# A change to a kernel

A Trainium2 kernel in raw Bass. Each change is traced through the code before it is run; then its result is given, and at the end why.

## The inputs

From the reference program:

~~~python
D_MODEL = 2048
BATCH = 1
SEQ = 256
DEPTH = 1
N_META = 16
MIX_WIDTH = D_MODEL
POOL_WIDTH = MIX_WIDTH // 2
CONV_WIDTH = MIX_WIDTH - POOL_WIDTH
POOL_WINDOWS = (2, 4, 8, 16)
N_POOL_GROUPS = len(POOL_WINDOWS)
POOL_GROUP_DIM = POOL_WIDTH // N_POOL_GROUPS
CONV_HEADS = 8
CONV_KSIZE = 31
IN_WIDTH = POOL_WIDTH + 2 * CONV_WIDTH
PEER_HEADS = 8
PEER_NKEYS = 128
PEER_EXPERTS = PEER_NKEYS * PEER_NKEYS
PEER_QDIM = 256
PEER_HALF = PEER_QDIM // 2
PEER_TOPK = 16
PEER_ROWS = 16
RMS_EPS = 1e-6
LN_EPS = 1e-5
kernel_name = "hymba_pool_conformer_peer_block"
_drawn_inputs = setup_inputs
def setup_inputs(seed: int = 0) -> dict:
    key = jax.random.key(seed)
    ks = jax.random.split(key, 20)
    f32 = jnp.float32
    D, L = D_MODEL, DEPTH
    def nrm(k, shape, scale):
        return jax.random.normal(k, shape, f32) * scale
    return {
        "x": nrm(ks[0], (BATCH, SEQ, D), 1.0),
        "meta_tokens": nrm(ks[1], (N_META, D), 1.0),
        "mix_norm_g": 1.0 + nrm(ks[2], (L, D), 0.02),
        "w_in": nrm(ks[3], (L, D, IN_WIDTH), D ** -0.5),
        "pool_w": nrm(ks[4], (L, N_POOL_GROUPS, POOL_GROUP_DIM, POOL_GROUP_DIM), POOL_GROUP_DIM ** -0.5),
        "pool_scale": 1.0 + nrm(ks[5], (L, POOL_WIDTH), 0.02),
        "conv_dw_w": nrm(ks[6], (L, CONV_KSIZE, CONV_WIDTH), CONV_KSIZE ** -0.5),
        "conv_dw_b": nrm(ks[7], (L, CONV_WIDTH), 0.02),
        "conv_ln_g": 1.0 + nrm(ks[8], (L, CONV_WIDTH), 0.02),
        "conv_ln_b": nrm(ks[9], (L, CONV_WIDTH), 0.02),
        "conv_pw_w": nrm(ks[10], (L, CONV_WIDTH, CONV_WIDTH), CONV_WIDTH ** -0.5),
        "conv_pw_b": nrm(ks[11], (L, CONV_WIDTH), 0.02),
        "w_out": nrm(ks[12], (L, MIX_WIDTH, D), MIX_WIDTH ** -0.5),
        "ffn_norm_g": 1.0 + nrm(ks[13], (L, D), 0.02),
        "peer_wq": nrm(ks[14], (L, D, PEER_HEADS * PEER_QDIM), D ** -0.5),
        "peer_keys": nrm(ks[15], (L, PEER_HEADS, 2, PEER_NKEYS, PEER_HALF), PEER_HALF ** -0.5),
        "peer_down": nrm(ks[16], (L, PEER_EXPERTS, D), D ** -0.5),
        "peer_up": nrm(ks[17], (L, PEER_EXPERTS, D), 0.5),
        "final_norm_g": 1.0 + nrm(ks[18], (D,), 0.02),
    }
def setup_inputs(seed=0):
    import zlib
    import numpy as np
    out = dict(_drawn_inputs(seed))
    spreads = {}
    factors = {}
    for name, (base, spread) in spreads.items():
        noise = np.random.default_rng([zlib.crc32(name.encode()), seed]).standard_normal(out[name].shape)
        drawn = base * np.exp(spread * noise) if base else spread * noise
        out[name] = __import__('jax').numpy.asarray(drawn.astype(out[name].dtype))
    for name, factor in factors.items():
        out[name] = (out[name] * factor).astype(out[name].dtype)
    return out
~~~

## The kernel

This version passes the check below. Parts that the changes do not touch are left out, as marked.

~~~python
from contextlib import ExitStack
import concourse.bass as bass
from concourse import mybir
P = 128
F32 = mybir.dt.float32
F32R = mybir.dt.float32r
BF16 = mybir.dt.bfloat16
U32 = mybir.dt.uint32
ALU = mybir.AluOpType
ACT = mybir.ActivationFunctionType
AX = mybir.AxisListType
D = 2048
KD = D // P
META, SEQ = 16, 256
T = META + SEQ
TT = SEQ // P
W = 1024
CT = W // P
TAPS = 31
PAD = TAPS - 1 - META
WINDOWS = (2, 4, 8, 16)
HEADS, TOPK, NKEYS = 8, 16, 128
SLOTS = HEADS * TOPK
RMS_EPS, LN_EPS = 1e-6, 1e-5
LOWEST = -3.4028235e38
CHUNK = 1024
PROJ_TILES = 3 * CT
C_CONV = 4 * CT
C_PROJ = 2 * PROJ_TILES
C_PW = CT
C_POOL = 2
C_OUT = 2 * KD
C_WQ = 2 * KD
FRONT = C_PROJ + C_PW + C_POOL + C_OUT + C_WQ
RAW = 4
PIECE = CHUNK // 2
SPLIT = 8
Q_PW = 2 * (C_PROJ - C_CONV)
Q_POOL = Q_PW + 2 * C_PW
Q_OUT = Q_POOL + 2 * C_POOL
Q_WQ = Q_OUT + 2 * C_OUT
Q_DOWN = Q_WQ + 2 * C_WQ
PIECES_WQ = 2 * C_WQ
UP0 = FRONT + 2 * NKEYS
HALF = NKEYS // 2
TOK = 4
PARTS = 3
PLAIN_TILES = 32
ROUTE_TILE = 24
CONV_OPS = TAPS + 1
RANK_OPS = 32
RANK_READ = (6, 16)
TAIL_OPS = 19
STEPS = SEQ // TOK
WARM = 13
V_MIX, V_PS, V_DW, V_DB, V_LG, V_LB, V_PB, V_FFN = 0, 16, 24, 272, 280, 288, 296, 304
V_COLS = 320
def bass_hymba_peer_block(nc, hT_d, x_d, front_d, down_d, up_d, keys_d, vec_d, fg_d, out_d):
    spill_d = nc.dram_tensor("residual", (P, TT, D), F32, kind="Internal").ap()
    base = nc.sbuf_base + (-nc.sbuf_base) % 64
    top = [base]
    def at(name, shape, dt, offset):
        return nc.alloc_sbuf_tensor_at(name, shape, dt, offset=offset)
    def place(name, shape, dt):
        n = 2 if dt == BF16 else 4
        for s in shape[1:]:
            n *= s
        offset = top[0]
        top[0] += n + (-n) % 32
        return at(name, shape, dt, offset), offset
    gated, o_gated = place("gated", [P, NKEYS, SEQ], F32)
    raw, o_raw = place("raw", [P, RAW, CHUNK], F32)
    wh, _ = place("wh", [P, SPLIT, PIECE], F32R)
    wl, _ = place("wl", [P, SPLIT, PIECE], F32R)
    xh, o_xh = place("xh", [P, KD, SEQ], F32R)
    xl, o_xl = place("xl", [P, KD, SEQ], F32R)
# ... lines 77 to 82 left out
    small, _ = place("small", [P, 16], F32)
# ... lines 84 to 88 left out
    ident = at("ident", [P, P], F32, o_ah)
# ... lines 90 to 93 left out
    def early(name, shape, offset, dt=F32):
        return at(name, shape, dt, o_gated + offset)
# ... lines 96 to 112 left out
    res = early("res", [P, TT, D], 98304)
    rstd1 = early("rstd1", [P, T], 116864)
    rstd2 = early("rstd2", [P, SEQ], 118016)
    vec = early("vec", [P, V_COLS], 119040)
    ones = early("ones", [P, P], 120320)
    junk = early("junk", [P, D], 120832)
    xn = early("xn", [P, TT, D], 0)
# ... lines 120 to 134 left out
    res2 = at("res2", [P, TT, D], F32, o_xl)
    fg = at("fg", [P, D], F32, o_xh)
    junk2 = at("junk2", [P, D], F32, o_xh + 8192)
    outb = at("outb", [P, TT, D], F32, o_raw)
    ctx = ExitStack()
    ps = ctx.enter_context(nc.psum_tensor("ps", [P, 8, 512], F32))
    def sem(name):
        return ctx.enter_context(nc.semaphore(name))
    s_hT = [sem(f"hT_loaded{g}") for g in range(4)]
    s_raw = [sem(f"raw_loaded{s}") for s in range(RAW)]
    s_vec, s_x, s_keys, s_fg, s_res2 = sem("vec_loaded"), sem("x_loaded"), sem("keys_loaded"), sem("fg_loaded"), sem("res2_loaded")
    s_spill, s_out = sem("residual_spilled"), sem("out_stored")
    ones_ready, iota_ready, pad_ready, ident_ready = sem("ones_ready"), sem("iota_ready"), sem("pad_ready"), sem("ident_ready")
    front_used, wh_ready, wl_ready, wq_low_ready, piece_used = (
        sem("front_used"), sem("wh_ready"), sem("wl_ready"), sem("wq_low_ready"), sem("piece_used"))
# ... lines 150 to 161 left out
    ssq3, sum3, var3, std3, rs3, xn_ready = sem("ssq3"), sem("sum3"), sem("var3"), sem("std3"), sem("rs3"), sem("xn_ready")
    xT_ps, xh_ready, xl_ready = sem("xT_ps"), sem("xh_ready"), sem("xl_ready")
# ... lines 164 to 169 left out
    var4, std4, rs4, fin = sem("var4"), sem("std4"), sem("rs4"), sem("fin")
    block = ctx.enter_context(nc.Block())
    def chunk(table, index):
        return table[bass.ds(index, 1)].rearrange("a p f -> (a p) f")
    def loads(c):
        return 16 * (c // RAW + 1)
    def gated_tile(i):
        return gated[:, bass.ds(i, 1), :].rearrange("p a t -> p (a t)")
    def bcast(ap, count):
        return ap.rearrange("p (n o) -> p n o", o=1).broadcast_to((P, ap.shape[1], count))
    def raw_piece(q):
        c = C_CONV + q // 2
        return raw[:, c % RAW, q % 2 * PIECE:(q % 2 + 1) * PIECE]
    def low_piece(q):
        return wl[:, q % SPLIT, :], raw_piece(q), wh[:, q % SPLIT, :].bitcast(F32)
    @block.sync
    def _(sp):
        def load_tokens(g):
            sp.dma_start(hT[:, 4 * g:4 * g + 4, :], hT_d[:, 4 * g:4 * g + 4, :]).then_inc(s_hT[g], 16)
        load_tokens(0)
        sp.dma_start(vec[:], vec_d).then_inc(s_vec, 16)
        for c, groups in enumerate(((1, 2), (3,), (), ())):
            sp.dma_start(raw[:, c, :], chunk(front_d, c)).then_inc(s_raw[c], 16)
            for g in groups:
                load_tokens(g)
        with sp.Fori(1, C_CONV // RAW + 1) as it:
            for u in range(RAW):
                sp.wait_ge(front_used, it * RAW + (u + 1 - RAW))
                sp.dma_start(raw[:, u, :], chunk(front_d, it * RAW + u)).then_inc(s_raw[u], 16)
        sp.dma_start(res[:], x_d).then_inc(s_x, 16)
        def after_split(c, it=0):
            q = 2 * (c - RAW - C_CONV) + 2
            sp.wait_ge(wl_ready, it * (2 * RAW) + (q if q <= Q_WQ else q - PIECES_WQ))
        first = C_CONV + RAW
        with sp.Fori(0, (FRONT - C_WQ - first) // RAW) as it:
            for u in range(RAW):
                after_split(first + u, it)
                sp.dma_start(raw[:, u, :], chunk(front_d, it * RAW + (first + u))).then_inc(s_raw[u], 16)
        sp.wait_ge(piece_used, Q_OUT)
        sp.dma_start(keys[:], keys_d).then_inc(s_keys, 16)
        for c in range(first + (FRONT - C_WQ - first) // RAW * RAW, FRONT - C_WQ + RAW):
            after_split(c)
            sp.dma_start(raw[:, c % RAW, :], chunk(front_d, c)).then_inc(s_raw[c % RAW], 16)
        with sp.Fori(1, C_WQ // RAW) as it:
            for u in range(RAW):
                c = FRONT - C_WQ + u
                sp.wait_ge(wq_low_ready, it * (2 * RAW) + (2 * (u - RAW) + 2))
                sp.dma_start(raw[:, c % RAW, :], chunk(front_d, it * RAW + c)).then_inc(s_raw[c % RAW], 16)
        for u in range(RAW):
            sp.wait_ge(wq_low_ready, PIECES_WQ + 2 * (u - RAW) + 2)
            sp.dma_start(raw[:, (FRONT + u) % RAW, :], chunk(down_d, u)).then_inc(s_raw[(FRONT + u) % RAW], 16)
        for table, begin, skip in ((down_d, FRONT, 1), (up_d, UP0, 0)):
            with sp.Fori(skip, 2 * NKEYS // RAW) as it:
                for u in range(RAW):
                    after_split(begin + u + (RAW if skip else 0), it - 1 if skip else it)
                    slot = (begin + u) % RAW
                    sp.dma_start(raw[:, slot, :], chunk(table, it * RAW + u)).then_inc(s_raw[slot], 16)
        for t in range(TT):
            for half in range(2):
                sp.wait_ge(fin, 4 * t + 2 * half + 2)
                cols = slice(half * 1024, (half + 1) * 1024)
                sp.dma_start(out_d[t][:, cols], outb[:, t, cols]).then_inc(s_out, 16)
        sp.wait_ge(s_out, 16 * 2 * TT)
    @block.gpsimd
    def _(pool):
        nc.gpsimd.memset(ones[:], 1.0).then_inc(ones_ready, 1)
        nc.gpsimd.memset(glu[:, :, 0:PAD], 0.0).then_inc(pad_ready, 1)
        nc.gpsimd.iota(iota[:], [[1, P]], base=0, channel_multiplier=0,
                       allow_small_or_imprecise_dtypes=True).then_inc(iota_ready, 1)
        nc.gpsimd.iota(small[:, 0:1], [[0, 1]], base=0, channel_multiplier=1,
                       allow_small_or_imprecise_dtypes=True).then_inc(iota_ready, 1)
        for n, (a, b) in enumerate(((0, 4), (8, 12), (0, 8))):
            pool.wait_ge(*((sq_ready, 2 * n + 2) if n < 2 else (sq_added, 2)))
            nc.gpsimd.tensor_tensor(squares[:, a:a + 4, :], squares[:, a:a + 4, :], squares[:, b:b + 4, :],
                                    ALU.add).then_inc(sq_added, 1)
        for k in range(KD):
            pool.wait_ge(hnh_ready, k + 1)
            nc.gpsimd.tensor_tensor(hnl[:, k, :], hn[:, k, :], hnh[:, k, :].bitcast(F32), ALU.subtract).then_inc(hnl_ready, 1)
        step = 0
        for g, window in enumerate(WINDOWS):
            tiles = slice(2 * g, 2 * g + 2)
            pool.wait_ge(xp_ready, 2 * g + 2)
            if g == 0:
                pool.wait_ge(rs1, 1)
                pool.wait_ge(ssq1, 1)
            nc.gpsimd.tensor_tensor(xp[:, tiles, :], xp[:, tiles, :],
                                    rstd1[:].rearrange("p (a t) -> p a t", a=1).broadcast_to((P, 2, T)),
                                    ALU.mult).then_inc(pool_step, 1)
            step += 1
            pool.wait_ge(pool_step, step)
            src, span = xp, 1
            while span < window:
                dst = sum_b if src is sum_a else sum_a
                lo = 2 * span - 1
                nc.gpsimd.tensor_tensor(dst[:, tiles, lo:T], src[:, tiles, lo:T], src[:, tiles, lo - span:T - span],
                                        ALU.add).then_inc(pool_step, 1)
                step += 1
                pool.wait_ge(pool_step, step)
                src, span = dst, 2 * span
            dst = sum_b if src is sum_a else sum_a
            nc.gpsimd.tensor_scalar(dst[:, tiles, META:T], src[:, tiles, META:T], 1.0 / window, None,
                                    ALU.mult).then_inc(pool_step, 1)
            step += 1
            pool.wait_ge(pool_step, step)
            nc.gpsimd.tensor_tensor(pooled[:, tiles, :], dst[:, tiles, META:T], xp[:, tiles, META:T],
                                    ALU.subtract).then_inc(pooled_ready, 1)
        with pool.Fori(0, 2 * HEADS // 2) as it:
            for u in range(2):
                for part in range(4):
                    q = Q_WQ + 4 * u + part
                    pool.wait_ge(wh_ready, it * 8 + (q + 1))
                    nc.gpsimd.tensor_tensor(*low_piece(q), ALU.subtract).then_inc(wq_low_ready, 1)
    @block.scalar
    def _(act):
# ... lines 284 to 291 left out
        def glu_gate(c, u):
            act.wait_ge(gate_ready, c + 1)
            nc.scalar.activation(sig[:, u, :], sig[:, u, :], ACT.Sigmoid).then_inc(sig_ready, 1)
        def high(q, count, it=0):
            for n in range(q, q + count):
                c = C_CONV + n // 2
                if n % 2 == 0:
                    act.wait_ge(s_raw[c % RAW], it * 16 + loads(c))
                if n >= SPLIT:
                    act.wait_ge(piece_used, it * 8 + (n - SPLIT + 1))
                nc.scalar.activation(wh[:, n % SPLIT, :], raw_piece(n), ACT.Copy).then_inc(wh_ready, 1)
# ... lines 303 to 310 left out
        def keep_xp(n):
            act.wait_ge(piece_used, 4 * (n + 1))
            nc.scalar.activation(xp[:, n, :], ps[:, n % 4, 0:T], ACT.Copy).then_inc(xp_ready, 1)
# ... lines 314 to 353 left out
        for t in range(TT):
            act.wait_ge(res_ready, 2 * t + 2)
            nc.scalar.activation(junk[:, t * 1024:(t + 1) * 1024], res[:, t, 0:1024], ACT.Square,
                                 accum_out=small[:, 8 + 3 * t:9 + 3 * t]).then_inc(half_ssq, 1)
        with act.Fori(5, 2 * C_OUT // 8) as it:
            high(Q_OUT, 8, it)
        high(Q_WQ, 6)
        act.wait_ge(half_ssq, TT)
        nc.scalar.activation(small[:, 1:2], small[:, 0:1], ACT.Sqrt).then_inc(table_ready, 1)
        for w in range(2):
            for t in range(TT):
                n = 2 * w + t
                act.wait_ge(res_ready, 4 + n + 1)
                nc.scalar.activation(junk[:, n * 512:(n + 1) * 512], res[:, t, 1024 + w * 512:1536 + w * 512], ACT.Square,
                                     accum_out=small[:, 9 + 3 * t + w:10 + 3 * t + w]).then_inc(ssq3, 1)
        act.wait_ge(var3, 1)
        nc.scalar.activation(small[:, 2:4], small[:, 2:4], ACT.Sqrt).then_inc(std3, 1)
        high(Q_WQ + 6, 2)
        act.dma_start(spill_d, res[:]).then_inc(s_spill, 16)
        for k in range(KD):
            act.wait_ge(xT_ps, k + 1)
            nc.scalar.activation(xh[:, k, :], ps[:, k % 8, 0:SEQ], ACT.Copy,
                                 scale=vec[:, V_FFN + k:V_FFN + k + 1]).then_inc(xh_ready, 1)
        def query(n, u):
            act.wait_ge(piece_used, n * 4 + (Q_WQ + 4))
            nc.scalar.activation(qT[:, u, :], ps[:, u, 0:SEQ], ACT.Copy).then_inc(q_ready, 1)
        for u in range(2):
            query(u, u)
# ... lines 382 to 387 left out
        def gelu_into(out, i, u):
            act.wait_ge(piece_used, i * 4 + (Q_DOWN + 4))
            nc.scalar.activation(out, ps[:, u, 0:SEQ], ACT.Gelu).then_inc(gelu_ready, 1)
        act.wait_ge(s_spill, 16)
        def direct_tiles(lo, hi):
            with act.Fori(lo // 2, hi // 2) as it:
                for u in range(2):
                    gelu_into(gated_tile(it * 2 + u), it * 2 + u, u)
                    high(Q_DOWN + 8 + 4 * u, 4, it)
# ... lines 397 to 403 left out
        for r in range(2):
            nc.scalar.activation(slot_key[:, r, :], ps[:, 4 + r, 0:SEQ], ACT.Copy).then_inc(slot_ready, 1)
        nc.scalar.activation(slot_gate[:, 0, :], ps[:, 6, 0:SEQ], ACT.Copy).then_inc(slot_ready, 1)
        direct_tiles(ROUTE_TILE, HALF)
        for i in (HALF, HALF + 1):
            gelu_into(gelu[:, i % 2, :], i, i % 2)
            high(Q_DOWN + 8 + 4 * (i % 2), 4, HALF // 2)
        def high_gated(i, u):
            nc.scalar.activation(ah[:, u, :], gated_tile(i), ACT.Copy).then_inc(ah_ready, 1)
        with act.Fori(HALF // 2 + 1, NKEYS // 2 - 1) as it:
            for u in range(2):
# ... lines 415 to 419 left out
            act.wait_ge(tile_ready, i - HALF - 1)
            gelu_into(gelu[:, u, :], i, u)
            high(Q_DOWN + 4 * i + 8, 4)
            if u == 0:
                for n in range(2):
                    high_gated(HALF + n, n)
        act.dma_start(res2[:], spill_d).then_inc(s_res2, 16)
        act.dma_start(fg[:], fg_d).then_inc(s_fg, 16)
        act.wait_ge(tile_ready, NKEYS - HALF)
        act.wait_ge(g_read, 2 * STEPS)
        q_up = Q_DOWN + 4 * NKEYS
        for lo, hi, shift in ((0, HALF // 2 - 1, HALF), (HALF // 2 - 1, NKEYS // 2 - 1, -HALF)):
            with act.Fori(lo, hi) as it:
                for u in range(2):
                    high(q_up + 8 + 4 * u, 4, it)
                    high_gated(it * 2 + (u + 2 + shift), u)
        nc.scalar.activation(small[:, 1:2], small[:, 0:1], ACT.Sqrt).then_inc(table_ready, 1)
        for t in range(TT):
            for w in range(4):
                act.wait_ge(h3_ready, 4 * t + w + 1)
                if t:
                    act.wait_ge(ssq4, w + 1)
                nc.scalar.activation(junk2[:, w * 512:(w + 1) * 512],
                                     res2[:, t, w * 512:(w + 1) * 512], ACT.Square,
                                     accum_out=small[:, 8 + 4 * t + w:9 + 4 * t + w]).then_inc(ssq4, 1)
            act.wait_ge(var4, t + 1)
            nc.scalar.activation(small[:, 6 + t:7 + t], small[:, 6 + t:7 + t], ACT.Sqrt).then_inc(std4, 1)
    @block.tensor
    def _(pe):
# ... lines 449 to 452 left out
        m.then_inc(warm, 1)
        def proj_tile(it, u, first=False):
            for half in range(2):
                c = 2 * u + half
                pe.wait_ge(s_raw[c % RAW], it * 32 + loads(c))
                for k in range(8):
                    kk = 8 * half + k
                    if first:
                        pe.wait_ge(hn_ready, kk + 1)
                    m = matmul(ps[:, u, 0:T], raw[:, c % RAW, k * P:(k + 1) * P], hn[:, kk, :],
                               start=(kk == 0), stop=(kk == KD - 1))
                m.then_inc(front_used, 1)
# ... lines 465 to 476 left out
        def split_products(out, weights, high_x, low_x, start, stop, swap=False):
            slot, cols = weights
            w_h, w_l = wh[:, slot, cols], wl[:, slot, cols]
            for a, b, begin, end in ((w_h, high_x, start, False), (w_h, low_x, False, False), (w_l, high_x, False, stop)):
                m = matmul(out, b, a, start=begin, stop=end) if swap else matmul(out, a, b, start=begin, stop=end)
            return m
        def piece_ready(q, it=0):
            if Q_WQ <= q < Q_DOWN:
                pe.wait_ge(wq_low_ready, it * 8 + (q - Q_WQ + 1))
            else:
                pe.wait_ge(wl_ready, it * 8 + (q + 1 - (PIECES_WQ if q >= Q_DOWN else 0)))
        def block_cols(k):
            return slice(k * P, (k + 1) * P)
# ... lines 490 to 533 left out
        for g in range(len(WINDOWS)):
# ... lines 535 to 537 left out
            for d in range(2):
                m = 2 * g + d
                pe.wait_ge(yl_ready, CT + m - 3)
                for k in range(2):
                    last = split_products(ps[:, m % 4, 0:SEQ], (q % SPLIT, block_cols(2 * d + k)),
                                          pooled_h[:, 2 * g + k, :], pooled_l[:, 2 * g + k, :], k == 0, k == 1)
            last.then_inc(piece_used, 1)
        for half in range(2):
            for n in range(KD):
                k = (n + CT) % KD
                pe.wait_ge(yl_ready, n + 1 if half == 0 else KD)
                for w in range(2):
                    q = Q_OUT + 2 * (half * KD + n) + w
                    piece_ready(q)
                    for t in range(TT):
                        tok = slice(t * P, (t + 1) * P)
                        last = split_products(ps[:, 4 * (1 - half) + 2 * t + w, :], (q % SPLIT, slice(0, PIECE)),
                                              xh[:, k, tok], xl[:, k, tok], n == 0, n == KD - 1, swap=True)
                    last.then_inc(piece_used, 1)
        pe.wait_ge(ident_ready, 1)
        for k in range(KD):
            if k >= 8:
                pe.wait_ge(xl_ready, k - 7)
            for t in range(TT):
                pe.wait_ge(xn_ready, k // 4 * TT + t + 1)
                last = nc.tensor.transpose(ps[:, k % 8, t * P:(t + 1) * P], xn[:, t, k * P:(k + 1) * P], ident[:])
            last.then_inc(xT_ps, 1)
        def query(it, v, first=False):
            if not (first and v < 2):
                pe.wait_ge(q_ready, it * 4 + (v - 1))
            elif v == 0:
                pe.wait_ge(xl_ready, 10)
            for part in range(4):
                q = Q_WQ + 4 * v + part
                piece_ready(q, it * 2)
                for k in range(4):
                    kk = 4 * part + k
                    if first and v == 0:
                        pe.wait_ge(xl_ready, kk + 1)
                    m = split_products(ps[:, v % 2, 0:SEQ], (q % SPLIT, block_cols(k)), xh[:, kk, :], xl[:, kk, :],
                                       kk == 0, kk == KD - 1)
                m.then_inc(piece_used, 1)
        def scores(it, v, first=False):
            head, half = v // 2, v % 2
            pe.wait_ge(q_ready, it * 4 + (v + 1))
            if not first:
                pe.wait_ge(rank, it * (2 * RANK_OPS) + ((head - 2) * RANK_OPS + RANK_READ[half]))
            for t in range(TT):
                key = keys[:, bass.ds(it * 4 + v, 1), :].rearrange("p a n -> p (a n)")
                m = matmul(ps[:, 2 + v, t * P:(t + 1) * P], qT[:, half, t * P:(t + 1) * P], key, start=True, stop=True)
            m.then_inc(score_done, 1)
        query(0, 0, first=True)
        pe.wait_ge(s_keys, 16)
        for v in range(1, 4):
            query(0, v, first=True)
            scores(0, v - 1, first=True)
        def queries(it, first=False):
            query(it, 0)
            scores(it - 1, 3, first=first)
            for v in range(1, 4):
                query(it, v)
                scores(it, v - 1)
        queries(1, first=True)
        with pe.Fori(2, HEADS // 2) as it:
            queries(it)
        scores(HEADS // 2 - 1, 3)
        def down_tile(it, u, first=False, steps=()):
            if not first:
                pe.wait_ge(gelu_ready, it * 2 + (u - 1))
            for part in range(4):
                q = Q_DOWN + 4 * u + part
                piece_ready(q, it)
                for k in range(4):
                    kk = 4 * part + k
                    m = split_products(ps[:, u, 0:SEQ], (q % SPLIT, block_cols(k)), xh[:, kk, :], xl[:, kk, :],
                                       kk == 0, kk == KD - 1)
                m.then_inc(piece_used, 1)
                if part % 2 and part // 2 < len(steps):
                    gate_step(*steps[part // 2])
        def gate_step(s, slot, first=False):
            if not first:
                pe.wait_ge(g_read, s - 1)
            pe.wait_ge(onehot_ready, s + 1)
            for n, part in [(n, part) for n in range(TOK) for part in range(PARTS)]:
                m = matmul(ps[:, 2 + slot, n * HALF:(n + 1) * HALF], one_j[:, slot, :, n],
                           gate_i[:, slot, part, :, n], start=(part == 0), stop=(part == PARTS - 1))
            m.then_inc(g_done, 1)
# ... lines 625 to 647 left out
        def up_part(t, u, part, start=False, stop=False):
            tok = slice(t * P, (t + 1) * P)
            return split_products(ps[:, 4 * t + part, :], ((q_up + 4 * u + part) % SPLIT, slice(0, PIECE)), ah[:, u, tok],
                                  al[u][:, tok], start, stop, swap=True)
        def up_tile(it, u, start=False):
            pe.wait_ge(al_ready, it * 2 + (u + 1))
            for part in range(4):
                piece_ready(q_up + 4 * u + part, it)
                if start:
                    pe.wait_ge(*((gelu_ready, NKEYS - 1 + part) if part < 2 else (g_read, 2 * STEPS)))
                for t in range(TT):
                    m = up_part(t, u, part, start)
                m.then_inc(piece_used, 1)
# ... lines 661 to 674 left out
    def _(dve):
        v_ = nc.vector
# ... lines 677 to 688 left out
        dve.wait_ge(rs1, 1)
        def low(q, count=4, it=0):
            for n in range(q, q + count):
                dve.wait_ge(wh_ready, it * 8 + (n + 1))
                v_.tensor_tensor(*low_piece(n), ALU.subtract).then_inc(wl_ready, 1)
        def conv_tile(c, u, pieces=()):
            dve.wait_ge(front_used, c * 4 + 4)
            v_.tensor_tensor(sig[:, u, :], ps[:, 2 * u + 1, 0:T], rstd1[:], ALU.mult).then_inc(gate_ready, 1)
            value = glu[:, bass.ds(c, 1), PAD:PAD + T].rearrange("p a t -> p (a t)")
            v_.tensor_tensor(value, ps[:, 2 * u, 0:T], rstd1[:], ALU.mult).then_inc(value_ready, 1)
            dve.wait_ge(value_ready, c + 1)
            dve.wait_ge(sig_ready, c + 1)
            v_.tensor_tensor(value, value, sig[:, u, :], ALU.mult).then_inc(glu_ready, 1)
            dve.wait_ge(glu_ready, c + 1)
            acc = cv[:, bass.ds(c, 1), :].rearrange("p a t -> p (a t)")
            for j in range(TAPS):
                x = glu[:, bass.ds(c, 1), j:j + SEQ].rearrange("p a t -> p (a t)")
                w = vec[:, bass.ds(c * TAPS + (V_DW + j), 1)]
                if j in pieces:
                    low(pieces[j], 4)
                if j >= 2:
                    dve.wait_ge(tap_done, c * CONV_OPS + (j - 1))
                if j == 0:
                    ins = v_.tensor_scalar(acc, x, w, vec[:, bass.ds(c + V_DB, 1)], ALU.mult, ALU.add)
                elif j == 1:
                    ins = v_.tensor_scalar(odd[:], x, w, None, ALU.mult)
                else:
                    dst = odd[:] if j % 2 else acc
                    ins = v_.scalar_tensor_tensor(out=dst, in0=x, scalar=w, in1=dst, op0=ALU.mult, op1=ALU.add)
                ins.then_inc(tap_done, 1)
            dve.wait_ge(tap_done, c * CONV_OPS + TAPS)
            v_.tensor_tensor(acc, acc, odd[:], ALU.add).then_inc(tap_done, 1)
            dve.wait_ge(tap_done, c * CONV_OPS + CONV_OPS)
        dve.wait_ge(pad_ready, 1)
        with dve.Fori(0, CT // 2 - 1) as it:
            for u in range(2):
                conv_tile(it * 2 + u, u)
        conv_tile(CT - 2, 0, pieces={27: 0})
        conv_tile(CT - 1, 1, pieces={4: 4, 20: 8})
        low(12, 4)
        dve.wait_ge(mean_done, 1)
        mean = ps[:, 5:6, 0:SEQ].broadcast_to((P, CT, SEQ))
        v_.scalar_tensor_tensor(out=cv[:], in0=mean, scalar=-1.0 / W, in1=cv[:], op0=ALU.mult, op1=ALU.add).then_inc(xc_ready, 1)
        low(16, 8)
        dve.wait_ge(var_done, 1)
# ... lines 734 to 745 left out
        for m in range(CT):
            dve.wait_ge(yh_ready, m + 1)
            v_.scalar_tensor_tensor(out=xl[:, CT + m, :], in0=ps[:, m % 4, 0:SEQ], scalar=vec[:, V_PB + m:V_PB + m + 1],
                                    in1=xh[:, CT + m, :].bitcast(F32), op0=ALU.add, op1=ALU.subtract).then_inc(yl_ready, 1)
            low(Q_PW + 8 + 2 * m, 2)
            if m % 2:
# ... lines 752 to 755 left out
        for m in range(CT):
            dve.wait_ge(yh_ready, CT + m + 1)
            v_.scalar_tensor_tensor(out=xl[:, m, :], in0=ps[:, m % 4, 0:SEQ], scalar=vec[:, V_PS + m:V_PS + m + 1],
                                    in1=xh[:, m, :].bitcast(F32), op0=ALU.mult, op1=ALU.subtract).then_inc(yl_ready, 1)
        low(Q_OUT + 4, 4)
        with dve.Fori(1, 5) as it:
            low(Q_OUT, 8, it)
        dve.wait_ge(s_x, 16)
        def join(half, w, t):
            part = res[:, t, half * 1024 + w * 512:half * 1024 + w * 512 + 512]
            v_.tensor_tensor(part, part, ps[:, 4 * (1 - half) + 2 * t + w, :], ALU.add).then_inc(res_ready, 1)
        dve.wait_ge(piece_used, Q_OUT + 2 * KD)
        for t in range(TT):
            for w in range(2):
# ... lines 770 to 772 left out
        for w in range(2):
            dve.wait_ge(piece_used, Q_WQ - 1 + w)
            for t in range(TT):
                join(1, w, t)
        dve.wait_ge(ssq3, 2 * TT)
        dve.wait_ge(half_ssq, TT)
        v_.tensor_reduce(small[:, 2:4], small[:, 8:14].rearrange("p (t n) -> p t n", t=TT), AX.X, ALU.add).then_inc(sum3, 1)
        dve.wait_ge(sum3, 1)
        v_.tensor_scalar(small[:, 2:4], small[:, 2:4], 1.0 / D, RMS_EPS, ALU.mult, ALU.add).then_inc(var3, 1)
        dve.wait_ge(std3, 1)
        v_.reciprocal(small[:, 2:4], small[:, 2:4]).then_inc(rs3, 1)
        dve.wait_ge(rs3, 1)
        for w in range(4):
            for t in range(TT):
                v_.tensor_scalar(xn[:, t, w * 512:(w + 1) * 512], res[:, t, w * 512:(w + 1) * 512], small[:, 2 + t:3 + t], None,
                                 ALU.mult).then_inc(xn_ready, 1)
        for k in range(KD):
            dve.wait_ge(xh_ready, k + 1)
            v_.scalar_tensor_tensor(out=xl[:, k, :], in0=ps[:, k % 8, 0:SEQ], scalar=vec[:, V_FFN + k:V_FFN + k + 1],
                                    in1=xh[:, k, :].bitcast(F32), op0=ALU.mult, op1=ALU.subtract).then_inc(xl_ready, 1)
        done = [0]
        def ranked(ins):
            ins.then_inc(rank, 1)
            done[0] += 1
            if done[0] >= 2:
                dve.wait_ge(rank, done[0] - 1)
        def top16(values, indices, source, rest):
            for t in range(TT):
                ranked(v_.max(values(t)[:, 0:8], source(t)))
            for t in range(TT):
                ranked(v_.max_index(indices(t)[:, 0:8], values(t)[:, 0:8], source(t)))
            for t in range(TT):
                ranked(v_.match_replace(rest(t), values(t)[:, 0:8], source(t), LOWEST))
            for t in range(TT):
                ranked(v_.max(values(t)[:, 8:16], rest(t)))
            for t in range(TT):
                ranked(v_.max_index(indices(t)[:, 8:16], values(t)[:, 8:16], rest(t)))
        for h in range(HEADS):
            for half in range(2):
                if h == HEADS - 1:
                    low(Q_DOWN + 4 * half, 4)
                dve.wait_ge(score_done, 2 * h + half + 1)
                top16(lambda t: sv[:, t, h, half, :], lambda t: si_u[:, t, h, half, :],
                      lambda t: ps[:, 2 + h % 2 * 2 + half, t * P:(t + 1) * P], lambda t: left[:, t, :])
            for t in range(TT):
                first = bcast(sv[:, t, h, 0, :], TOPK)
                second = sv[:, t, h, 1:2, :].broadcast_to((P, TOPK, TOPK))
                ranked(v_.tensor_tensor(cand[:, t, :].rearrange("p (a b) -> p a b", a=TOPK), first, second, ALU.add))
            top16(lambda t: topv[:, t, h, :], lambda t: pos[:, t, h, :], lambda t: cand[:, t, :], lambda t: cand_left[:, t, :])
            assert done[0] == RANK_OPS * (h + 1)
        dve.wait_ge(rank, RANK_OPS * HEADS)
        def down_low(it, u, parts=range(4)):
            for part in parts:
                low(Q_DOWN + 4 * u + part, 1, it)
        steps = [0]
        def tailed(ins):
            ins.then_inc(tail, 1)
            steps[0] += 1
        flat = "p t h k -> p (t h k)"
        top = topv[:].rearrange("p t h k -> p (t h) k")
        exp_ = route[:, 2].rearrange("p t (h k) -> p (t h) k", h=HEADS)
        v_.tensor_tensor(exp_, top, top[:, :, 0:1].broadcast_to((P, TT * HEADS, TOPK)), ALU.subtract).then_inc(z_ready, 1)
        tailed(v_.tensor_copy(si[:].rearrange("p t h c k -> p (t h c k)"), si_u[:].rearrange("p t h c k -> p (t h c k)")))
        tailed(v_.tensor_scalar(pos_u[:, 0, :], pos[:].rearrange(flat), 4, None, ALU.logical_shift_right))
        tailed(v_.tensor_scalar(pos_u[:, 1, :], pos[:].rearrange(flat), TOPK - 1, None, ALU.bitwise_and))
        dve.wait_ge(tail, 3)
        tailed(v_.tensor_copy(pos_f[:], pos_u[:]))
        for u in range(2):
            down_low(1, u)
        dve.wait_ge(e_ready, 1)
        tailed(v_.tensor_reduce(norm[:, 0, :], exp_, AX.X, ALU.add))
        dve.wait_ge(tail, 5)
        tailed(v_.reciprocal(norm[:, 1, :], norm[:, 0, :]))
        dve.wait_ge(tail, 6)
        tailed(v_.tensor_tensor(exp_, exp_, bcast(norm[:, 1, :], TOPK), ALU.mult))
# ... lines 848 to 866 left out
        def plain(lo, hi):
            with dve.Fori(lo // 2, hi // 2) as it:
                for u in range(2):
                    down_low(it, u)
        def onehots(s, u, half, first=False):
            if not first:
                dve.wait_ge(g_done, s - 1)
            tok = bass.ds((s - (STEPS if half == 0 else 0)) * TOK, TOK)
            first_key, second_key = (slot_key[:, r:r + 1, tok] for r in range(2))
            v_.tensor_tensor(one_i[:, u], iota_tok[:, half * HALF:(half + 1) * HALF, :],
                             first_key.broadcast_to((P, HALF, TOK)), ALU.is_equal).then_inc(eq_ready, 1)
            v_.tensor_tensor(one_j[:, u], iota_tok[:], second_key.broadcast_to((P, P, TOK)), ALU.is_equal).then_inc(eq_ready, 1)
            dve.wait_ge(eq_ready, s * 2 + 2)
            v_.tensor_tensor(gate_i[:, u], one_i[:, u].rearrange("p (a i) t -> p a i t", a=1).broadcast_to((P, PARTS, HALF, TOK)),
                             slot_gate[:, :, tok].rearrange("p r (a t) -> p r a t", a=1).broadcast_to((P, PARTS, HALF, TOK)),
                             ALU.mult).then_inc(onehot_ready, 1)
        def take(s, u, half):
            dve.wait_ge(g_done, s + 1)
            dst = gated[:, half * HALF:(half + 1) * HALF, bass.ds((s - (STEPS if half == 0 else 0)) * TOK, TOK)]
            got = ps[:, 2 + u, 0:TOK * HALF].rearrange("p (t i) -> p i t", t=TOK)
            if half:
                v_.tensor_copy(dst, got).then_inc(g_read, 1)
            else:
                v_.tensor_tensor(dst, dst, got, ALU.mult).then_inc(g_read, 1)
        def meet(i, u):
            dve.wait_ge(gelu_ready, i + 1)
            v_.tensor_tensor(gated_tile(i), gated_tile(i), gelu[:, u, :], ALU.mult).then_inc(tile_ready, 1)
# ... lines 894 to 923 left out
        def low_gated(i, n, u):
            dve.wait_ge(ah_ready, n + 1)
            v_.tensor_tensor(al[u][:], gated_tile(i), ah[:, u, :].bitcast(F32), ALU.subtract).then_inc(al_ready, 1)
        def one_step_tile(it, u):
            down_low(it, u)
            onehots(it * 2 + u, u, 0)
            take(it * 2 + (u - 2), u, 0)
            meet(it * 2 + (u - 1), 1 - u)
# ... lines 932 to 945 left out
        for lo, hi, shift in ((0, HALF // 2 - 1, HALF), (HALF // 2 - 1, NKEYS // 2 - 1, -HALF)):
            with dve.Fori(lo, hi) as it:
                for u in range(2):
                    low(q_up + 8 + 4 * u, 4, it)
                    low_gated(it * 2 + (u + 2 + shift), it * 2 + (u + 2), u)
        dve.wait_ge(s_res2, 16)
        dve.wait_ge(s_fg, 16)
        for t in range(TT):
            for w in range(4):
                dve.wait_ge(quarter_done, 4 * t + w + 1)
                part = res2[:, t, w * 512:(w + 1) * 512]
                v_.tensor_tensor(part, part, ps[:, 4 * t + w, :], ALU.add).then_inc(h3_ready, 1)
            dve.wait_ge(ssq4, 4 * t + 4)
            mean = small[:, 6 + t:7 + t]
            v_.tensor_reduce(mean, small[:, 8 + 4 * t:12 + 4 * t], AX.X, ALU.add).then_inc(sum4, 1)
            dve.wait_ge(sum4, t + 1)
            v_.tensor_scalar(mean, mean, 1.0 / D, RMS_EPS, ALU.mult, ALU.add).then_inc(var4, 1)
            dve.wait_ge(std4, t + 1)
            v_.reciprocal(mean, mean).then_inc(rs4, 1)
            dve.wait_ge(rs4, t + 1)
            for w in range(4):
                cols = slice(w * 512, (w + 1) * 512)
                v_.scalar_tensor_tensor(out=outb[:, t, cols], in0=res2[:, t, cols], scalar=mean, in1=fg[:, cols],
                                        op0=ALU.mult, op1=ALU.mult).then_inc(fin, 1)
    ctx.close()
def kernel(**inputs):
    import numpy as np
    import concourse.bacc as bacc
    from concourse.bass_utils import run_bass_kernel_spmd
    a = {k: np.asarray(v) for k, v in inputs.items()}
    def columns(v, n):
        return v.reshape(n, P).T
    def stationary(w):
        rows, cols = w.shape
        w = w.reshape(rows // (8 * P), 8, P, cols // P, P).transpose(3, 0, 2, 1, 4)
        return w.reshape(-1, P, CHUNK)
    h = np.concatenate([a["meta_tokens"], a["x"][0]], axis=0)
    w_in = a["w_in"][0]
    conv = w_in[:, W:].reshape(D, 2, CT, P).transpose(0, 2, 1, 3).reshape(D, 2 * W)
    w_in = np.concatenate([conv, w_in[:, :W]], axis=1)
    pool_w = a["pool_w"][0].reshape(2, 2, 2, P, 2, P).transpose(0, 3, 1, 4, 2, 5).reshape(2, P, CHUNK)
    w_out = a["w_out"][0].reshape(2, CT, P, 2, CHUNK)[::-1].transpose(3, 0, 1, 2, 4).reshape(-1, P, CHUNK)
    front = np.concatenate([stationary(w_in), stationary(a["conv_pw_w"][0]), pool_w, w_out, stationary(a["peer_wq"][0])])
    assert front.shape[0] == FRONT
    dw = a["conv_dw_w"][0].reshape(TAPS, CT, P).transpose(2, 1, 0).reshape(P, CT * TAPS)
    vec = np.concatenate([
        columns(a["mix_norm_g"][0], KD), columns(a["pool_scale"][0], CT), dw, columns(a["conv_dw_b"][0], CT),
        columns(a["conv_ln_g"][0], CT), columns(a["conv_ln_b"][0], CT), columns(a["conv_pw_b"][0], CT),
        columns(a["ffn_norm_g"][0], KD)], axis=1)
    up = a["peer_up"][0].reshape(2, HALF, P, 2, CHUNK)[::-1].transpose(0, 1, 3, 2, 4).reshape(2 * NKEYS, P, CHUNK)
    arrays = {
        "hT": h.T.reshape(KD, P, T).transpose(1, 0, 2),
        "x": a["x"][0].reshape(TT, P, D).transpose(1, 0, 2),
        "front": front,
        "down": a["peer_down"][0].reshape(NKEYS, P, 2, 8, P).transpose(0, 2, 4, 3, 1).reshape(2 * NKEYS, P, CHUNK),
        "up": up,
        "keys": a["peer_keys"][0].transpose(3, 0, 1, 2).reshape(P, 2 * HEADS, NKEYS),
        "vec": vec,
        "fg": np.broadcast_to(a["final_norm_g"], (P, D)),
    }
    arrays = {f"in_{k}": np.ascontiguousarray(v) for k, v in arrays.items()}
    nc = bacc.Bacc("TRN2", target_bir_lowering=False, num_devices=1, dynamic_dma_scratch_size=1024)
    aps = [nc.dram_tensor(k, v.shape, mybir.dt.from_np(v.dtype), kind="ExternalInput").ap() for k, v in arrays.items()]
    out = nc.dram_tensor("out", (TT, P, D), F32, kind="ExternalOutput").ap()
    bass_hymba_peer_block(nc, *aps, out)
    r = run_bass_kernel_spmd(nc, [arrays], core_ids=[0])
    return r.results[0]["out"].reshape(1, SEQ, D)
~~~

## The check

Each version is built for the chip and then run in the instruction-level simulator with its race detector on. The run must end, and the outputs must be finite and agree with the reference within bounds. A version can fail by a data race, a semaphore race, a deadlock, NaN or inf, wrong values, a read of memory that it has not written, or a refusal by the build. The simulator fills memory that was never written with NaN and refuses most reads of bytes that still belong to an earlier tile.

## Change 1, to the kernel above

~~~diff
--- before.py
+++ after.py
@@ -192,11 +192,18 @@
             sp.dma_start(raw[:, c, :], chunk(front_d, c)).then_inc(s_raw[c], 16)
             for g in groups:
                 load_tokens(g)
-        with sp.Fori(1, C_CONV // RAW + 1) as it:
-            for u in range(RAW):
-                sp.wait_ge(front_used, it * RAW + (u + 1 - RAW))
-                sp.dma_start(raw[:, u, :], chunk(front_d, it * RAW + u)).then_inc(s_raw[u], 16)
-        sp.dma_start(res[:], x_d).then_inc(s_x, 16)
+        def load_rows(part):
+            cols = slice(part * 512, (part + 1) * 512)
+            sp.dma_start(res[:, :, cols], x_d[:, :, cols]).then_inc(s_x, 16)
+        load_rows(0)
+        for part in range(4):
+            lo = 1 + 2 * part
+            with sp.Fori(lo, lo + 2) as it:
+                for u in range(RAW):
+                    sp.wait_ge(front_used, it * RAW + (u + 1 - RAW))
+                    sp.dma_start(raw[:, u, :], chunk(front_d, it * RAW + u)).then_inc(s_raw[u], 16)
+            if part < 3:
+                load_rows(part + 1)
         def after_split(c, it=0):
             q = 2 * (c - RAW - C_CONV) + 2
             sp.wait_ge(wl_ready, it * (2 * RAW) + (q if q <= Q_WQ else q - PIECES_WQ))
@@ -225,11 +232,11 @@
                     slot = (begin + u) % RAW
                     sp.dma_start(raw[:, slot, :], chunk(table, it * RAW + u)).then_inc(s_raw[slot], 16)
         for t in range(TT):
-            for half in range(2):
-                sp.wait_ge(fin, 4 * t + 2 * half + 2)
-                cols = slice(half * 1024, (half + 1) * 1024)
+            for w in range(4):
+                sp.wait_ge(fin, 4 * t + w + 1)
+                cols = slice(w * 512, (w + 1) * 512)
                 sp.dma_start(out_d[t][:, cols], outb[:, t, cols]).then_inc(s_out, 16)
-        sp.wait_ge(s_out, 16 * 2 * TT)
+        sp.wait_ge(s_out, 16 * 4 * TT)
     @block.gpsimd
     def _(pool):
         nc.gpsimd.memset(ones[:], 1.0).then_inc(ones_ready, 1)
@@ -372,7 +379,7 @@
         act.dma_start(spill_d, res[:]).then_inc(s_spill, 16)
         for k in range(KD):
             act.wait_ge(xT_ps, k + 1)
-            nc.scalar.activation(xh[:, k, :], ps[:, k % 8, 0:SEQ], ACT.Copy,
+            nc.scalar.activation(xh[:, k, :], ps[:, 2 + k % 6, 0:SEQ], ACT.Copy,
                                  scale=vec[:, V_FFN + k:V_FFN + k + 1]).then_inc(xh_ready, 1)
         def query(n, u):
             act.wait_ge(piece_used, n * 4 + (Q_WQ + 4))
@@ -423,8 +430,6 @@
             if u == 0:
                 for n in range(2):
                     high_gated(HALF + n, n)
-        act.dma_start(res2[:], spill_d).then_inc(s_res2, 16)
-        act.dma_start(fg[:], fg_d).then_inc(s_fg, 16)
         act.wait_ge(tile_ready, NKEYS - HALF)
         act.wait_ge(g_read, 2 * STEPS)
         q_up = Q_DOWN + 4 * NKEYS
@@ -433,6 +438,9 @@
                 for u in range(2):
                     high(q_up + 8 + 4 * u, 4, it)
                     high_gated(it * 2 + (u + 2 + shift), u)
+            if shift > 0:
+                act.dma_start(res2[:], spill_d).then_inc(s_res2, 16)
+                act.dma_start(fg[:], fg_d).then_inc(s_fg, 16)
         nc.scalar.activation(small[:, 1:2], small[:, 0:1], ACT.Sqrt).then_inc(table_ready, 1)
         for t in range(TT):
             for w in range(4):
@@ -554,26 +562,14 @@
                         last = split_products(ps[:, 4 * (1 - half) + 2 * t + w, :], (q % SPLIT, slice(0, PIECE)),
                                               xh[:, k, tok], xl[:, k, tok], n == 0, n == KD - 1, swap=True)
                     last.then_inc(piece_used, 1)
-        pe.wait_ge(ident_ready, 1)
-        for k in range(KD):
-            if k >= 8:
-                pe.wait_ge(xl_ready, k - 7)
-            for t in range(TT):
-                pe.wait_ge(xn_ready, k // 4 * TT + t + 1)
-                last = nc.tensor.transpose(ps[:, k % 8, t * P:(t + 1) * P], xn[:, t, k * P:(k + 1) * P], ident[:])
-            last.then_inc(xT_ps, 1)
         def query(it, v, first=False):
-            if not (first and v < 2):
+            if not first:
                 pe.wait_ge(q_ready, it * 4 + (v - 1))
-            elif v == 0:
-                pe.wait_ge(xl_ready, 10)
             for part in range(4):
                 q = Q_WQ + 4 * v + part
                 piece_ready(q, it * 2)
                 for k in range(4):
                     kk = 4 * part + k
-                    if first and v == 0:
-                        pe.wait_ge(xl_ready, kk + 1)
                     m = split_products(ps[:, v % 2, 0:SEQ], (q % SPLIT, block_cols(k)), xh[:, kk, :], xl[:, kk, :],
                                        kk == 0, kk == KD - 1)
                 m.then_inc(piece_used, 1)
@@ -586,10 +582,27 @@
                 key = keys[:, bass.ds(it * 4 + v, 1), :].rearrange("p a n -> p (a n)")
                 m = matmul(ps[:, 2 + v, t * P:(t + 1) * P], qT[:, half, t * P:(t + 1) * P], key, start=True, stop=True)
             m.then_inc(score_done, 1)
-        query(0, 0, first=True)
+        pe.wait_ge(ident_ready, 1)
+        for k in range(KD + 6):
+            if k < KD:
+                if k >= 6:
+                    pe.wait_ge(xl_ready, k - 5)
+                for t in range(TT):
+                    pe.wait_ge(xn_ready, k // 4 * TT + t + 1)
+                    last = nc.tensor.transpose(ps[:, 2 + k % 6, t * P:(t + 1) * P], xn[:, t, k * P:(k + 1) * P], ident[:])
+                last.then_inc(xT_ps, 1)
+            kk = k - 6
+            if kk >= 0:
+                q = Q_WQ + kk // 4
+                piece_ready(q)
+                pe.wait_ge(xl_ready, kk + 1)
+                last = split_products(ps[:, 0, 0:SEQ], (q % SPLIT, block_cols(kk % 4)), xh[:, kk, :], xl[:, kk, :],
+                                      kk == 0, kk == KD - 1)
+                if kk % 4 == 3:
+                    last.then_inc(piece_used, 1)
         pe.wait_ge(s_keys, 16)
         for v in range(1, 4):
-            query(0, v, first=True)
+            query(0, v, first=(v == 1))
             scores(0, v - 1, first=True)
         def queries(it, first=False):
             query(it, 0)
@@ -705,7 +718,7 @@
                 x = glu[:, bass.ds(c, 1), j:j + SEQ].rearrange("p a t -> p (a t)")
                 w = vec[:, bass.ds(c * TAPS + (V_DW + j), 1)]
                 if j in pieces:
-                    low(pieces[j], 4)
+                    low(*pieces[j])
                 if j >= 2:
                     dve.wait_ge(tap_done, c * CONV_OPS + (j - 1))
                 if j == 0:
@@ -723,8 +736,8 @@
         with dve.Fori(0, CT // 2 - 1) as it:
             for u in range(2):
                 conv_tile(it * 2 + u, u)
-        conv_tile(CT - 2, 0, pieces={27: 0})
-        conv_tile(CT - 1, 1, pieces={4: 4, 20: 8})
+        conv_tile(CT - 2, 0, pieces={20: (0, 2), 27: (2, 2), 30: (4, 2)})
+        conv_tile(CT - 1, 1, pieces={4: (6, 2), 12: (8, 4)})
         low(12, 4)
         dve.wait_ge(mean_done, 1)
         mean = ps[:, 5:6, 0:SEQ].broadcast_to((P, CT, SEQ))
@@ -760,7 +773,7 @@
         low(Q_OUT + 4, 4)
         with dve.Fori(1, 5) as it:
             low(Q_OUT, 8, it)
-        dve.wait_ge(s_x, 16)
+        dve.wait_ge(s_x, 16 * 4)
         def join(half, w, t):
             part = res[:, t, half * 1024 + w * 512:half * 1024 + w * 512 + 512]
             v_.tensor_tensor(part, part, ps[:, 4 * (1 - half) + 2 * t + w, :], ALU.add).then_inc(res_ready, 1)
@@ -788,7 +801,7 @@
                                  ALU.mult).then_inc(xn_ready, 1)
         for k in range(KD):
             dve.wait_ge(xh_ready, k + 1)
-            v_.scalar_tensor_tensor(out=xl[:, k, :], in0=ps[:, k % 8, 0:SEQ], scalar=vec[:, V_FFN + k:V_FFN + k + 1],
+            v_.scalar_tensor_tensor(out=xl[:, k, :], in0=ps[:, 2 + k % 6, 0:SEQ], scalar=vec[:, V_FFN + k:V_FFN + k + 1],
                                     in1=xh[:, k, :].bitcast(F32), op0=ALU.mult, op1=ALU.subtract).then_inc(xl_ready, 1)
         done = [0]
         def ranked(ins):
@@ -818,6 +831,8 @@
                 first = bcast(sv[:, t, h, 0, :], TOPK)
                 second = sv[:, t, h, 1:2, :].broadcast_to((P, TOPK, TOPK))
                 ranked(v_.tensor_tensor(cand[:, t, :].rearrange("p (a b) -> p a b", a=TOPK), first, second, ALU.add))
+            if h == HEADS - 1:
+                low(Q_DOWN + 8, 4)
             top16(lambda t: topv[:, t, h, :], lambda t: pos[:, t, h, :], lambda t: cand[:, t, :], lambda t: cand_left[:, t, :])
             assert done[0] == RANK_OPS * (h + 1)
         dve.wait_ge(rank, RANK_OPS * HEADS)
@@ -831,14 +846,13 @@
         flat = "p t h k -> p (t h k)"
         top = topv[:].rearrange("p t h k -> p (t h) k")
         exp_ = route[:, 2].rearrange("p t (h k) -> p (t h) k", h=HEADS)
+        down_low(1, 1)
         v_.tensor_tensor(exp_, top, top[:, :, 0:1].broadcast_to((P, TT * HEADS, TOPK)), ALU.subtract).then_inc(z_ready, 1)
         tailed(v_.tensor_copy(si[:].rearrange("p t h c k -> p (t h c k)"), si_u[:].rearrange("p t h c k -> p (t h c k)")))
         tailed(v_.tensor_scalar(pos_u[:, 0, :], pos[:].rearrange(flat), 4, None, ALU.logical_shift_right))
         tailed(v_.tensor_scalar(pos_u[:, 1, :], pos[:].rearrange(flat), TOPK - 1, None, ALU.bitwise_and))
         dve.wait_ge(tail, 3)
         tailed(v_.tensor_copy(pos_f[:], pos_u[:]))
-        for u in range(2):
-            down_low(1, u)
         dve.wait_ge(e_ready, 1)
         tailed(v_.tensor_reduce(norm[:, 0, :], exp_, AX.X, ALU.add))
         dve.wait_ge(tail, 5)
@@ -950,11 +964,12 @@
                     low_gated(it * 2 + (u + 2 + shift), it * 2 + (u + 2), u)
         dve.wait_ge(s_res2, 16)
         dve.wait_ge(s_fg, 16)
-        for t in range(TT):
+        def join_experts(t):
             for w in range(4):
                 dve.wait_ge(quarter_done, 4 * t + w + 1)
                 part = res2[:, t, w * 512:(w + 1) * 512]
                 v_.tensor_tensor(part, part, ps[:, 4 * t + w, :], ALU.add).then_inc(h3_ready, 1)
+        def last_rstd(t):
             dve.wait_ge(ssq4, 4 * t + 4)
             mean = small[:, 6 + t:7 + t]
             v_.tensor_reduce(mean, small[:, 8 + 4 * t:12 + 4 * t], AX.X, ALU.add).then_inc(sum4, 1)
@@ -963,10 +978,18 @@
             dve.wait_ge(std4, t + 1)
             v_.reciprocal(mean, mean).then_inc(rs4, 1)
             dve.wait_ge(rs4, t + 1)
-            for w in range(4):
+        def normalise(t, quarters):
+            for w in quarters:
                 cols = slice(w * 512, (w + 1) * 512)
-                v_.scalar_tensor_tensor(out=outb[:, t, cols], in0=res2[:, t, cols], scalar=mean, in1=fg[:, cols],
+                v_.scalar_tensor_tensor(out=outb[:, t, cols], in0=res2[:, t, cols], scalar=small[:, 6 + t:7 + t], in1=fg[:, cols],
                                         op0=ALU.mult, op1=ALU.mult).then_inc(fin, 1)
+        join_experts(0)
+        last_rstd(0)
+        normalise(0, (0, 1))
+        join_experts(1)
+        normalise(0, (2, 3))
+        last_rstd(1)
+        normalise(1, range(4))
     ctx.close()
 def kernel(**inputs):
     import numpy as np
~~~

### Trace

1. The diff, hunk by hunk.
- sync: `x_d` is loaded in four column parts (`s_x` +16 each), between runs of the front loop; output goes in eight stores.
- scalar, xT phase: `xh` is copied from bank `2 + k % 6`, not `k % 8`. `res2`/`fg` loads move after the first up loop.
- tensor: transposes use banks 2 to 7; query 0 in bank 0 is interleaved six transposes behind; `query` loses its two first-case waits.
- vector: `pieces` carries (start, count); `s_x` wait becomes 64; `xl` reads bank `2 + k % 6`; `low(Q_DOWN + 8, 4)` and `down_low(1, 1)` come before `z_ready`; the tail is split into three functions.

2. Front loop trips. Parts 0 to 3 give `it` = 1-2, 3-4, 5-6, 7-8, the same eight trips as `Fori(1, 9)`. First wait: 1*4+1-4 = 1. Middle trip `it`=5, u=0: 17. Last: 8*4+4-4 = 32. Every slot wait is unchanged. `s_x` reaches 64 only when all four parts have landed, and the only printed wait is for 64, so no partial count is trusted even with several DMAs in flight.

3. Does the early row load hit a live buffer? `res` spans 98304 to 98304+16384 = 114688 within `gated`. Previously its load followed `front_used` >= 32; now `load_rows(0)` has no preceding wait. The printed neighbours `rstd1` (116864), `rstd2`, `vec`, `ones`, `junk` (120832 to 129024) and `xn` (0 to 16384) do not touch it. The offsets of `hT`, `squares`, `hn`, `glu`, `cv` are left out. No printed overlap exists, so this stays a risk, not a finding.

4. Transpose banks. k=0..5 write banks 2..7. k=6 rewrites bank 2 after `xl_ready` >= 1; the vector read of k=0 itself follows `xh_ready` >= 1, so both readers are done. k=15 uses bank 5, last used by k=9, and waits `xl_ready` >= 10. All three formulas agree on `2 + k % 6`. The earlier contents of banks 0..3 (half 1) are read by `join(1, w, t)`; `xn_ready` comes after `ssq3`, which needs every `res_ready`, so those reads are complete before k=0. Banks 4..7 were joined earlier on the vector queue.

5. Query 0. kk = k-6 runs 0..15 for k = 6..21. At k=6 the wait is `xl_ready` >= 1, with transposes 0..5 already issued; at k=15, `xl_ready` >= 10; at k=21, `xl_ready` >= 16, all sixteen transposes issued. No cycle. `piece_ready` asks `wq_low_ready` 1..4, and gpsimd produces these from `wh` pieces that scalar makes before its xT loop. `piece_used` grows at kk = 3, 7, 11, 15, four in total, as before. Does an interleaved transpose clear query 0's bits? Per the Trainium skill's PSUM page a zero region is one bank, and transposes never write bank 0.

6. Removed waits. `query(0, 1, first=True)` writes bank 1, whose last reader was `join(1, 1, 0)`, finished before `xn_ready`. v=2 and v=3 wait `q_ready` >= 1 and 2, as before. `scores(0, 0)` writes bank 2, last used by k=12; `xl_ready` >= 16 has passed. Banks 3, 4 and 5 hold k=13, 14 and 15, equally covered.

7. `xh`/`xl` overwritten while the output projection reads them? `xT_ps` increments only after the preceding matmuls in TensorE program order, and matmuls complete in that order, so all w_out products have read first.

8. Convolution pieces. Tile 6 takes pieces 0-1 at j=20, 2-3 at 27, 4-5 at 30; tile 7 takes 6-7 at 4, 8-11 at 12; then `low(12, 4)`. The sequence is gapless and `wl_ready` reaches 16. Does moving pieces 4-5 into tile 6 block? Their chunk 34 needs `front_used` >= 31, from PE's tile 7, which by the reuse of banks 2 and 3 needs tile 5's reads, already done. The remaining question is whether scalar makes piece 5 before `glu_gate` of tile 7, which would wait for `gate_ready` 8 from a later vector instruction. Scalar's order there is left out. Before, only pieces 0..3 had to precede. Moving 8-11 from j=20 to 12 adds no cross-engine event within the tile: `piece_used` 4 was already required at that tile.

9. Down pieces. The old order was `z_ready`, then pieces +8..+15, then `e_ready`. Now +8..+11 precede the final `top16` and +12..+15 precede `z_ready`. Scalar makes +8..+11 after `piece_used` Q_DOWN+4 and +12..+15 after Q_DOWN+8. The vector pieces +0..+7 are done within head 7, so PE can reach both counts. The new cycle would exist only if scalar waited for `z_ready` before those two tiles. Its exp code does not appear in the printed part; lines 397 to 403 follow the `direct_tiles` definition and could hold it. No printed line places that wait earlier. Piece order remains monotone, and the later `down_low` indices are untouched.

10. Reload of `res2` and `fg`. They now follow `act.wait_ge(tile_ready, NKEYS - HALF)` and the first up loop, which is later than before; the last down gelu already required all down `piece_used`, so PE is done with `xh`/`xl`. `res2` fills 16384 bytes of `xl`, `fg` 8192 of `xh`, and `junk2` starts at 8192. Vector waits both semaphores before reading. First tuple has shift 64, second -64, so each load is issued once.

11. Tail. Fin counts: `normalise(0, (0, 1))` gives 1-2, `(2, 3)` gives 3-4, t=1 gives 5-8; sync waits 1..8 in that order, then 128 = 16*8. Scalar at t=1 waits `h3_ready` 5..8, produced by `join_experts(1)` after `rs4` 1, which needs only scalar's t=0 work. `last_rstd(1)` waits `ssq4` 8. `small[:, 6]` is read for the quarters 2-3 while scalar writes columns 12..15, disjoint bytes. Scalar's next write to a mean is column 7, after `var4` 2. `outb` lies over `raw`; the last `raw` readers are scalar `high`, awaited through `wh_ready`, and vector's own `low`, covered by tensor's `wl_ready` waits ahead of `quarter_done`.

12. Weighing. No certain fault follows from the printed lines. The riskiest access in print is the query 0 accumulation beside transposes, closed by `pe.wait_ge(xl_ready, kk + 1)` and the bank split. Residual risks sit in unseen lines: scalar's order around `glu_gate` and exp (a deadlock), and an early buffer under `res` (a race). The forecast is a pass with moderate confidence.

Verdict before the run: it passes the check (chance of passing: 70 in 100).

### Result

The version passed the check.

## Why change 1 passed

A near version deadlocked:

~~~text
DeadlockException: Deadlock detected!
simulate(): machine quiescent with 34 timeline(s) still parked — deadlock:
  core 0 I-1021: parked on SemWait { wait: SyncWait { sync_type: semaphore, id: 159, ant_name: Some("res_ready"), wait_mode: sem_ge_imm, wait_value: Some(2), wait_reg: None }, receive_overhead_ns: 8 }
  core 0 I-2975: parked on SemWait { wait: SyncWait { sync_type: semaphore, id: 121, ant_name: Some("wl_ready"), wait_mode: sem_ge_imm, wait_value: Some(93), wait_reg: None }, receive_overhead_ns: 29 }
[cut]
~~~

From that version to this one:

~~~diff
--- before.py
+++ after.py
@@ -196,4 +196,5 @@
             cols = slice(part * 512, (part + 1) * 512)
             sp.dma_start(res[:, :, cols], x_d[:, :, cols]).then_inc(s_x, 16)
+        load_rows(0)
         for part in range(4):
             lo = 1 + 2 * part
@@ -203,5 +204,5 @@
                     sp.dma_start(raw[:, u, :], chunk(front_d, it * RAW + u)).then_inc(s_raw[u], 16)
             if part < 3:
-                load_rows(part)
+                load_rows(part + 1)
         def after_split(c, it=0):
             q = 2 * (c - RAW - C_CONV) + 2
@@ -212,5 +213,4 @@
                 after_split(first + u, it)
                 sp.dma_start(raw[:, u, :], chunk(front_d, it * RAW + (first + u))).then_inc(s_raw[u], 16)
-        load_rows(3)
         sp.wait_ge(piece_used, Q_OUT)
         sp.dma_start(keys[:], keys_d).then_inc(s_keys, 16)
~~~

The easiest place to break is the row load feeding `dve.wait_ge(s_x, 16 * 4)`. Before that wait, vector runs `low(Q_OUT + 4, 4)` and `dve.Fori(1, 5)` with `low(Q_OUT, 8, it)`. With `Q_OUT` = 52, that leaves `wl_ready` at 52 + 32 + 8 = 92.

In the near version `load_rows(3)` stood after the sync loop whose `after_split` waits rise to 12*8 + 8 = 104. Sync could not pass the wait for 94, so the fourth part was never issued. `s_x` stayed at 48, vector never joined, and `wl_ready` stayed at 92.

The message fits. `wl_ready` >= 93 is likely tensor's `piece_ready(92)`; sync's own waits there are even. `res_ready` >= 2 is scalar's wait before the first `Square` of `res`.

Here `load_rows(0)` comes before the front loops and `load_rows(part + 1)` issues part 3 after trips 5 and 6. The highest wait in front of it is `front_used` >= 24, which needs no `wl_ready`. All four loads are thus issued before the split loop, as the single load was in the starting kernel. The rule comes from the code: an in-order issuer must not hold a load behind a count that the load's own waiter produces only after its wait for that load.

On a chip. No chip run of this version is shown, and a pass in the simulator leaves that open.

The trace in hindsight. The deciding step is 2. It shows that `s_x` needs all four parts and that the waits around them are `front_used` only. It never asks whether the loads precede the `wl_ready` waits, nor counts vector's 92 against sync's 104, so the real deadlock risk is closed only in part.

Steps 3, 8 and 9 rested on left-out lines: the buffers under `res`, scalar's order around `glu_gate`, and the `z_ready` consumer. The pass settles these in the simulator: no race was reported on the early row load, and neither suspected cycle occurs. The bank rotation and query 0 interleaving in steps 4 to 6 recount correctly.

To carry over. When a load is split into parts interleaved with other loads on one in-order queue, take the last part and compare every wait in front of it with the highest count its consumer's engine produces before waiting for that load.
